# A change to a kernel

A Trainium2 kernel in raw Bass. Each change is traced through the code before it is run; then its result is given, and at the end why.

## The inputs

From the reference program:

~~~python
D_MODEL = 2048
BATCH = 1
SEQ = 512
DEPTH = 1
HEAD_DIM = 64
ATTN_HEADS = 16
ATTN_KV_HEADS = 4
ATTN_GROUP = ATTN_HEADS // ATTN_KV_HEADS
ATTN_WIDTH = ATTN_HEADS * HEAD_DIM
KV_WIDTH = ATTN_KV_HEADS * HEAD_DIM
WINDOW = 128
BLOCK = 128
RWKV_HEADS = 16
RWKV_HEAD_SIZE = 64
RWKV_WIDTH = RWKV_HEADS * RWKV_HEAD_SIZE
DECAY_RANK = 64
ICLR_RANK = 64
VRES_RANK = 32
GATE_RANK = 160
SHIFT_WIDTH = 3 * RWKV_WIDTH + DECAY_RANK + ICLR_RANK + GATE_RANK
FFN_HIDDEN = -(-8 * D_MODEL // (3 * 256)) * 256
IN_SPLITS = (ATTN_WIDTH, KV_WIDTH, KV_WIDTH, SHIFT_WIDTH, D_MODEL, D_MODEL)
N_IN = sum(IN_SPLITS)
NORM_EPS = 1e-5
LNX_EPS = 64e-5
kernel_name = 'hybrid_swa_sink_alibi_rwkv7_gated_swiglu'
_drawn_inputs = setup_inputs
def setup_inputs(seed: int = 0) -> dict:
    key = jax.random.key(seed)
    ks = jax.random.split(key, 32)
    L, D, C = DEPTH, D_MODEL, RWKV_WIDTH
    def nrm(k, shape, scale):
        return jax.random.normal(k, shape, jnp.float32) * scale
    def uni(k, shape, lo, hi):
        return jax.random.uniform(k, shape, jnp.float32, lo, hi)
    return {
        'x': nrm(ks[0], (BATCH, SEQ, D), 1.0),
        'norm_mix': 1.0 + nrm(ks[1], (L, D), 0.02),
        'norm_ffn': 1.0 + nrm(ks[2], (L, D), 0.02),
        'norm_final': 1.0 + nrm(ks[3], (D,), 0.02),
        'w_in': nrm(ks[4], (L, D, N_IN), D ** -0.5),
        'attn_sinks': nrm(ks[5], (L, ATTN_HEADS), 0.5),
        'tshift_mix': uni(ks[6], (L, SHIFT_WIDTH), 0.0, 1.0),
        'decay_up': nrm(ks[7], (L, DECAY_RANK, C), 0.1 * DECAY_RANK ** -0.5),
        'decay_bias': uni(ks[8], (L, C), -5.0, 1.0),
        'iclr_up': nrm(ks[9], (L, ICLR_RANK, C), 0.1 * ICLR_RANK ** -0.5),
        'iclr_bias': nrm(ks[10], (L, C), 0.1),
        'gate_up': nrm(ks[11], (L, GATE_RANK, C), GATE_RANK ** -0.5),
        'k_k': 0.85 + nrm(ks[12], (L, C), 0.05),
        'k_a': 1.0 + nrm(ks[13], (L, C), 0.05),
        'r_k': nrm(ks[14], (L, RWKV_HEADS, RWKV_HEAD_SIZE), 0.1),
        'lnx_w': 1.0 + nrm(ks[15], (L, C), 0.02),
        'lnx_b': nrm(ks[16], (L, C), 0.02),
        'vres_down': nrm(ks[17], (L - 1, D, VRES_RANK), D ** -0.5),
        'vres_mix': uni(ks[18], (L - 1, VRES_RANK), 0.0, 1.0),
        'vres_up': nrm(ks[19], (L - 1, VRES_RANK, C), VRES_RANK ** -0.5),
        'vres_bias': 1.0 + nrm(ks[20], (L - 1, C), 0.1),
        'w_branch_attn': nrm(ks[21], (L, ATTN_WIDTH, D), ATTN_WIDTH ** -0.5),
        'w_branch_rwkv': nrm(ks[22], (L, C, D), C ** -0.5),
        'w_out': nrm(ks[23], (L, D, D), D ** -0.5),
        'ffn_gate': nrm(ks[24], (L, D, FFN_HIDDEN), D ** -0.5),
        'ffn_up': nrm(ks[25], (L, D, FFN_HIDDEN), D ** -0.5),
        'ffn_down': nrm(ks[26], (L, FFN_HIDDEN, D), FFN_HIDDEN ** -0.5),
    }
def setup_inputs(seed=0):
    import zlib
    import numpy as np
    out = dict(_drawn_inputs(seed))
    spreads = {}
    factors = {'norm_mix': 4.288,
     'norm_ffn': 13.488,
     'norm_final': 25.405,
     'attn_sinks': 154.244,
     'decay_up': 22.786,
     'iclr_up': 4.41,
     'iclr_bias': 4.307,
     'k_k': 45.403,
     'k_a': 3.442,
     'lnx_w': 64.0,
     'lnx_b': 64.0}
    for name, (base, spread) in spreads.items():
        noise = np.random.default_rng([zlib.crc32(name.encode()), seed]).standard_normal(out[name].shape)
        drawn = base * np.exp(spread * noise) if base else spread * noise
        out[name] = __import__('jax').numpy.asarray(drawn.astype(out[name].dtype))
    for name, factor in factors.items():
        out[name] = (out[name] * factor).astype(out[name].dtype)
    return out
~~~

## The kernel

This version passes the check below. Parts that the changes do not touch are left out, as marked.

~~~python
import math
from contextlib import ExitStack
import numpy as np
import concourse.bass as bass
from concourse import mybir
P = 128
D_MODEL, T_SEQ = 2048, 512
KD = D_MODEL // P
HEADS, HD = 16, 64
KV_HEADS = 4
GROUP = HEADS // KV_HEADS
WIDTH = HEADS * HD
KV_WIDTH = KV_HEADS * HD
PAIRS = WIDTH // P
# ... lines 15 to 21 stand in the diff
DECAY_RANK, ICLR_RANK, GATE_RANK = 64, 64, 160
FFN_HIDDEN = -(-8 * D_MODEL // (3 * 256)) * 256
GROUPS_F = 4
FG = FFN_HIDDEN // P // GROUPS_F
NORM_EPS, LNX_EPS = 1e-5, 64e-5
# ... lines 27 to 41 left out
NCST = 10
UNITS = 2 * NB
ATT_FILL = ({"first": 0, "scores": 6, "probs": 4, "out": 2},
            {"first": 8, "scores": 2, "probs": 1, "out": 2})
FILL_TILE0 = (ATT_TILES, LOW0, RW0)
# ... lines 47 to 56 stand in the diff
    off += FFN0
    return g * FGRP + i * 2 + off, off % 2, g * (FGRP // 2) + i + off // 2
class Arena:
    def __init__(self, nc, at):
        self.nc, self.at = nc, at
    def __call__(self, name, shape, dt=mybir.dt.float32):
        size = int(np.prod(shape)) * (1 if dt == mybir.dt.uint8 else 4)
        t = self.nc.alloc_sbuf_tensor_at(name, [P] + list(shape), dt, offset=self.at)
        self.at += -(-size // 32) * 32
        return t
def build_layer(nc, xT, w_slots, w_ups, w_gu, w_down, norms, pair_cst, low_mu,
                sinks, consts, scan_lq, level_masks, att_cst, out):
    f32, f32r, u8 = mybir.dt.float32, mybir.dt.float32r, mybir.dt.uint8
    ALU, ACT = mybir.AluOpType, mybir.ActivationFunctionType
    AX = mybir.AxisListType.X
    MUL, ADD, SUB = ALU.mult, ALU.add, ALU.subtract
    V, A, PE = nc.vector, nc.scalar, nc.tensor
# ... lines 74 to 83 left out
    ident, ones, head_ones, head_mean, head_center = (cst[:, i, :] for i in range(5))
    norm_g = keep("norm_g", [3, KD])
    front = Arena(nc, keep.at)
# ... lines 87 to 92 left out
    start = Arena(nc, front.at)
# ... lines 94 to 96 left out
    qkv = Arena(nc, front.at)
# ... lines 98 to 100 left out
    vtok = [qkv(f"vtok{g}", [NB, P]) for g in range(STAGES)]
    assert qkv.at <= start.at
    att = Arena(nc, start.at)
# ... lines 104 to 110 left out
    rowmax, negmax, rowsum, sinkexp, rowinv = (
        [att(f"{n}{i}", [GROUP]) for i in range(2)]
        for n in ("rowmax", "negmax", "rowsum", "sinkexp", "rowinv"))
    rw = Arena(nc, front.at)
    scanlq = rw("scanlq", [T_SEQ + 3 * P])
# ... lines 116 to 123 stand in the diff
        rw(n, [T_SEQ]) for n in ("kkbuf", "kap", "tmp2", "gbuf", "bonus"))
    scratch_end = rw.at
    zq = rw("zq", [NB, 2, P])
    lq = rw("lq", [2, NB, 3, P])
    Lt = rw("Lt", [2, NB, P])
    Ln = rw("Ln", [2, NB, CHUNK])
# ... lines 130 to 136 stand in the diff
    gout = [rw(f"gout{i}", [T_SEQ]) for i in range(2)]
    back = Arena(nc, keep.at)
    M_hi, M_lo = back("M_hi", [KD, T_SEQ], f32r), back("M_lo", [KD, T_SEQ], f32r)
    late = Arena(nc, back.at)
    rstd = late("rstd", [T_SEQ])
# ... lines 142 to 149 left out
    ffn = Arena(nc, keep.at)
# ... lines 151 to 153 left out
    merged_end = keep.at + 2 * KD * T_SEQ * 4
# ... lines 155 to 157 left out
    assert ffn.at <= merged_end
    assert max(rw.at, att.at, early.at, late.at, fend.at) <= nc.sbuf_usable_end
    with ExitStack() as ctx:
        def sem(name):
            return ctx.enter_context(nc.semaphore(name))
        dense = [ctx.enter_context(nc.psum_tensor(f"dense{i}", [P, T_SEQ], f32)) for i in range(2)]
        R = [ctx.enter_context(nc.psum_tensor(f"work{i}", [P, T_SEQ], f32)) for i in range(6)]
        RX, RW, RP = (R[3], R[2]), R[4], (R[5], R[0])
        RL = (R[2], R[0])
# ... lines 167 to 190 left out
            sem("tok_done"), sem("tok_read"), sem("g_done"), sem("g_read"))
        xb_read = sem("xb_read")
        l_read = sem("l_read")
        ln_done, ln_read, lv_done, lv_read = (
            sem("ln_done"), sem("ln_read"), sem("lv_done"), sem("lv_read"))
# ... lines 196 to 201 stand in the diff
        y_done, y_ready = sem("y_done"), sem("y_ready")
        cen_done, cen_read = sem("cen_done"), sem("cen_read")
        var_done, var_read, var_root = sem("var_done"), sem("var_read"), sem("var_root")
        y_fin, y_stored = sem("y_fin"), sem("y_stored")
        gate_ready, gate_stored = sem("gate_ready"), [sem(f"gate_stored{s}") for s in range(2)]
# ... lines 207 to 223 left out
        heads = [slice(e * HD, e * HD + HD) for e in range(2)]
        assert HD == CHUNK
# ... lines 226 to 229 left out
        def by_block(ap):
            return ap.rearrange("p (t n) -> p t n", t=NB)
        def of_head(bank, e):
# ... lines 233 to 254 left out
        def _(sp):
# ... lines 256 to 295 left out
            sp.wait_ge(y_done, PAIRS)
            for h in range(PAIRS):
                end = min(2 * h + 2, KD - 1)
# ... lines 299 to 356 left out
        def _(pool):
            def low_part(ix, cols=SLOT):
                n, s, _ = ix
                pool.wait_ge(hi_ready, n + 1)
                nc.gpsimd.tensor_tensor(wlo[s][:, 0:cols], raw[s][:, 0:cols],
                                        whi[s][:, 0:cols].bitcast(f32), SUB).then_inc(lo_ready, 1)
# ... lines 363 to 392 left out
        def _(act):
            act.sem_inc(evacuated, 2)
            act.sem_inc(pt_read, 1)
            act.sem_inc(pv_read, 2)
            act.sem_inc(cen_read, 1)
            act.sem_inc(y_stored, 16)
            for s in range(2):
                act.sem_inc(gate_stored[s], 16)
                act.sem_inc(x2_stored[s], 16)
            def copy(dst, src, scale=1.0):
                return A.activation(dst, src, ACT.Copy, scale=scale)
            def split(ix, cols=SLOT):
# ... lines 405 to 408 left out
                copy(whi[s][:, 0:cols], raw[s][:, 0:cols]).then_inc(hi_ready, 1)
            act.wait_ge(norms_loaded, 16)
            def hi_part(k):
                act.wait_ge(x_loaded[k // 2], 16)
                copy(H_hi[:, k, :], X[:, k, :], norm_g[:, 0, k:k + 1]).then_inc(h_hi_ready, 1)
            def square(k):
                if k >= 4:
                    act.wait_ge(sq_used[k % 2], k // 2 - 1)
                A.activation(sq[k % 4][:], X[:, k, :], ACT.Square).then_inc(sq_ready, 1)
# ... lines 418 to 427 left out
            copy(kT[0][:], dense[0][:]).then_inc(evacuated, 1)
            split(index(0, 2, 2))
            act.wait_ge(tile_done, 2)
            copy(vT[0][:], dense[1][:]).then_inc(evacuated, 1)
            act.wait_ge(ms_ready, 1)
            A.activation(rstd1[:], rstd1[:], ACT.Sqrt).then_inc(rms_ready, 1)
            for n in range(1, ATT_TILES):
                split(index(0, 2, n + 2))
            for g in range(STAGES):
# ... lines 437 to 440 left out
                def exps(w):
# ... lines 442 to 447 left out
                    A.activation(sinkexp[w % 2][:], sinkexp[w % 2][:], ACT.Exp).then_inc(exp_done, 1)
                act.wait_ge(vt_done, g + 1)
                copy(vtok[g][:], by_block(R[0][:])).then_inc(vtok_ready, 1)
                exps(0)
                fill("first")
                for w in range(UNITS):
# ... lines 454 to 460 left out
                    copy(pT[:, 1, :], R[0][:]).then_inc(pt_read, 1)
# ... lines 462 to 474 left out
            A.activation(low[1][:], low[1][:], ACT.Sigmoid)
            A.activation(low[2][:], low[2][:], ACT.Sigmoid).then_inc(low_ready, 1)
            act.wait_ge(rw_loaded, 48)
            with act.Fori(0, PAIRS // 2) as i:
                for u in range(2):
# ... lines 480 to 483 left out
                    def gate_step(tile, k):
# ... lines 485 to 489 left out
                        A.activation(gout[tile % 2][:], gout[tile % 2][:], ACT.Sigmoid
# ... lines 491 to 498 left out
                    A.activation(grow[:], R[0][:], ACT.Sigmoid, bias=c[:, C_DB:C_DB + 1]
                                 ).then_inc(up_read, 1)
                    A.activation(icl[:], R[1][:], ACT.Sigmoid, bias=c[:, C_IB:C_IB + 1]
                                 ).then_inc(up_read, 1)
                    copy(gbuf[:], R[2][:]).then_inc(up_read, 1)
                    act.wait_ge(cum_ready, p + 1)
# ... lines 505 to 510 stand in the diff
                    front_tile(2)
                    fill("prep")
                    for bank, dst, count in ((R[1], btok, 1), (R[2], ktok, 2), (R[0], vtk, 3)):
                        act.wait_ge(tok_done, p * 3 + count)
                        copy(dst[:], by_block(bank[:])).then_inc(tok_read, 1)
                    fill("tok")
                    for w in range(2 * NB):
                        act.wait_ge(g_read, p * (2 * NB) + w + 1)
                        copy(Lt[:, w % 2, w // 2, :], g_bank(w)[:, 0:P]).then_inc(l_read, 1)
                    fill("solve")
# ... lines 521 to 528 stand in the diff
                        act.wait_ge(w1_done, p * LEVELS + level + 1)
                        copy(W1[:], R_half(RW)).then_inc(w1_read, 1)
                        act.wait_ge(x_done, p * LEVELS + level + 1)
                        for e in range(2):
                            done = copy(Xc[heads[e], :, heads[0]], of_head(RX[0], e))
# ... lines 534 to 548 stand in the diff
                    fill("u")
                    fill("state")
                    act.wait_ge(y_done, p + 1)
                    copy(csum[:], R[5][:]).then_inc(y_ready, 1)
                    fill("y")
                    act.wait_ge(cen_done, p + 1)
                    copy(kkbuf[:], R[0][:])
                    A.activation(tmp1[:], R[0][:], ACT.Square).then_inc(cen_read, 1)
                    fill("center")
                    act.wait_ge(var_read, p + 2)
                    A.activation(tmp2[:], tmp2[:], ACT.Sqrt).then_inc(var_root, 1)
            act.wait_ge(tile_done, MERGE0)
            for k in range(KD - 1):
                act.wait_ge(ystage_loaded[k // 2], 16)
                copy(H_hi[:, k, :], ystage[:, k, :]).then_inc(yb_hi, 1)
            act.wait_ge(y_fin, PAIRS)
            copy(H_hi[:, KD - 1, :], bonus[:]).then_inc(yb_hi, 1)
            with act.Fori(0, KD // 2) as i:
                for u in range(2):
# ... lines 568 to 570 left out
                    copy(tile_of(M_hi, m), mrg[u][:]).then_inc(m_hi_ready, 1)
            with act.Fori(0, KD // 2) as i:
                for u in range(2):
# ... lines 574 to 578 left out
                    A.activation(sqx[:], x2[u][:], ACT.Square).then_inc(x2sq_ready, 1)
                    copy(tile_of(H_hi, m), x2[u][:], norm_g[:, 1, bass.ds(m, 1)]).then_inc(x2_hi, 1)
            act.wait_ge(ms2_ready, 1)
            A.activation(rstd[:], rstd[:], ACT.Sqrt).then_inc(rms2_ready, 1)
            def hidden(g, t, cols):
                for u in range(2):
                    if u == 1:
                        hn = g * FG + t
                        act.wait_ge(gate_n_ready, hn + 1)
                        A.activation(gate_s[:], gate_n[:], ACT.Silu).then_inc(silu_ready, 1)
                    split(ffn_index(g, t, u + 2), cols)
                    if u == 1:
                        act.wait_ge(hid_ready, hn + 1)
                        copy(tile_of(G_hi, t), hid[:]).then_inc(g_hi_ready, 1)
            def last_square(m):
                act.wait_ge(fin_ready, m + 1)
                act.wait_ge(acc_ready, m + KD + 1)
                A.activation(fsq[:], tile_of(resid, m), ACT.Square).then_inc(fsq_ready, 1)
# ... lines 597 to 615 left out
            A.activation(rstd[:], rstd[:], ACT.Sqrt).then_inc(rms2_ready, 1)
        @block.vector
        def _(dve):
            dve.sem_inc(var_read, 1)
            dve.sem_inc(bank_read, 2)
            dve.sem_inc(acc_ready, 1)
            def fence():
                V.drain()
# ... lines 624 to 626 left out
            for k in range(KD):
                dve.wait_ge(h_hi_ready, k + 1)
                V.scalar_tensor_tensor(H_lo[:, k, :], X[:, k, :], norm_g[:, 0, k:k + 1],
                                       H_hi[:, k, :].bitcast(f32), MUL, SUB).then_inc(h_lo_ready, 1)
# ... lines 631 to 640 left out
            V.tensor_scalar(rstd1[:], R[0][:], 1.0 / D_MODEL, NORM_EPS, MUL, ADD).then_inc(ms_ready, 1)
# ... lines 642 to 647 left out
            def evacuate(dst, n, s):
                dve.wait_ge(tile_done, n + 1)
                V.tensor_tensor(dst, rstd1[:], dense[s][:], MUL).then_inc(evacuated, 1)
            def evacuate_qkv(g, j):
# ... lines 652 to 656 left out
                else:
                    dve.wait_ge(tile_done, n + 1)
                    V.scalar_tensor_tensor(qT[g][:, j - 2, :], dense[n % 2][:], HD ** -0.5, rstd1[:],
                                           MUL, MUL).then_inc(evacuated, 1)
            def shift(dst, mu, scratch=tmp1):
# ... lines 662 to 665 left out
                V.scalar_tensor_tensor(dst, scratch[:], mu, cur, MUL, ADD).then_inc(shifted, 1)
# ... lines 667 to 669 left out
            for g in range(STAGES):
# ... lines 671 to 679 left out
                def stats(w):
# ... lines 681 to 687 left out
                    for h in range(GROUP):
                        V.scalar_tensor_tensor(
# ... lines 690 to 692 left out
                            MUL, ADD)
                    fence()
                    V.tensor_reduce(rowmax[s][:], probs[s][:, :, k0:2 * BLOCK], AX, ALU.max)
                    fence()
                    sinks_e = sink[:, head0:head0 + GROUP]
                    V.tensor_tensor(rowmax[s][:], rowmax[s][:], sinks_e, ALU.max)
                    fence()
                    V.tensor_scalar(negmax[s][:], rowmax[s][:], -1.0, None, MUL)
                    V.tensor_tensor(sinkexp[s][:], sinks_e, rowmax[s][:], SUB).then_inc(stats_ready, 1)
                def normalise(w):
                    s = w % 2
                    dve.wait_ge(exp_done, g * UNITS + w + 1)
                    V.tensor_tensor(rowsum[s][:], rowsum[s][:], sinkexp[s][:], ADD)
                    fence()
                    V.reciprocal(rowinv[s][:], rowsum[s][:])
                    fence()
                    k0 = first_key(w % NB)
                    for h in range(GROUP):
                        p_h = probs[s][:, h, k0:2 * BLOCK]
                        last = V.tensor_scalar(p_h, p_h,
                                               rowinv[s][:, h:h + 1], None, MUL)
                    last.then_inc(probs_ready, 1)
                stats(0)
                fill("first")
                for w in range(UNITS):
                    normalise(w)
                    if w + 1 < UNITS:
                        stats(w + 1)
                    for place in ("scores", "probs", "out"):
# ... lines 722 to 729 stand in the diff
                    p = i * 2 + u
                    n0 = i * (2 * RW_TILES) + RW0 + u * RW_TILES
                    c = cp[u]
                    col = lambda k: c[:, k:k + 1]
                    s0 = (RW0 + u * RW_TILES) % 2
# ... lines 735 to 740 left out
                    zn, q = zq[:, :, 0, :], zq[:, :, 1, :]
# ... lines 742 to 745 left out
                    fence()
                    V.tensor_scalar(kkbuf[:], kbuf[:], col(C_KK), None, MUL)
                    fence()
                    V.tensor_tensor(tmp1[:], kkbuf[:], kkbuf[:], MUL).then_inc(ksq_ready, 1)
# ... lines 750 to 755 stand in the diff
                    V.scalar_tensor_tensor(kbuf[:], tmp2[:], 1.0, kbuf[:], ADD, MUL)
                    fence()
                    dve.wait_ge(exps_ready, p + 1)
                    V.tensor_tensor(kap[:], kbuf[:], grow[:], MUL)
                    evacuate(proj[:, 1:T_SEQ + 1], n0 + 1, 1 - s0)
                    shift(rbuf[:], col(C_MUR), csum)
                    dve.wait_ge(kn_done, p + 1)
                    V.tensor_scalar(tmp1[:], R[3][:], 1e-24, None, ALU.max).then_inc(kn_read, 1)
                    fence()
                    V.tensor_tensor(q, by_block(rbuf[:]), by_block(a_in[:]), MUL)
                    V.scalar_tensor_tensor(tmp2[:], rbuf[:], col(C_RK), kbuf[:], MUL, MUL)
                    dve.wait_ge(kn_root, p + 1)
                    V.reciprocal(tmp1[:], tmp1[:])
                    fence()
                    V.scalar_tensor_tensor(kkbuf[:], kkbuf[:], -1.0, tmp1[:], MUL, MUL)
                    fence()
                    V.tensor_tensor(zn, zn, by_block(kkbuf[:]), MUL)
                    V.scalar_tensor_tensor(tmp1[:], icl[:], -1.0, kkbuf[:], MUL, MUL)
                    fence()
                    V.tensor_tensor(icl[:], tmp1[:], grow[:], MUL).then_inc(prep_ready, 1)
                    evacuate(proj[:, 1:T_SEQ + 1], n0 + 2, s0)
                    shift(vbuf[:], col(C_MUV))
                    V.tensor_copy(Y[:].rearrange("p e t n -> p (e t) n"), wide(ident, 2 * NB))
                    fence()
                    dve.wait_ge(bonus_done, p + 1)
                    dve.wait_ge(y_stored, p * 16 + 16)
                    V.tensor_tensor(bonus[:], vbuf[:], R[3][:], MUL).then_inc(bonus_read, 1)
                    fill("prep")
                    fill("tok")
                    for t in range(NB):
# ... lines 786 to 793 stand in the diff
                    for level in range(LEVELS):
                        dve.wait_ge(x_done, p * LEVELS + level + 1)
                        for e in range(2):
                            done = V.tensor_copy(Xc[heads[e], :, heads[1]], of_head(RX[1], e))
                        done.then_inc(xb_read, 1)
                        fill("level_a")
                        for e in range(2):
                            dve.wait_ge(p2_done, p * (2 * LEVELS) + 2 * level + e + 1)
                            dve.sem_inc(p2_seen, 1)
                            mask = masks[:, P + level * HALF:P + (level + 1) * HALF]
                            V.copy_predicated(
                                second_halves(Y[:, e], level),
                                wide(mask, NB).rearrange("p t (g n) -> p t g n", n=2 << level),
                                R_half(RP[e]).rearrange("p t (g n) -> p t g n", n=2 << level)
# ... lines 808 to 831 stand in the diff
                        fill(place)
                    dve.wait_ge(var_done, p + 1)
                    V.tensor_scalar(tmp2[:], R[1][:], LNX_EPS, None, ADD).then_inc(var_read, 1)
                    dve.wait_ge(var_root, p + 1)
                    V.reciprocal(tmp1[:], tmp2[:])
                    fence()
                    V.tensor_tensor(kkbuf[:], kkbuf[:], tmp1[:], MUL)
                    fence()
                    V.tensor_scalar(kkbuf[:], kkbuf[:], col(C_LW), col(C_LB), MUL, ADD)
                    fence()
                    V.tensor_tensor(kkbuf[:], kkbuf[:], bonus[:], ADD)
                    fence()
                    V.tensor_tensor(bonus[:], kkbuf[:], gbuf[:], MUL).then_inc(y_fin, 1)
            for k in range(PAIRS, KD):
                dve.wait_ge(yb_hi, k + 1)
                V.tensor_tensor(H_lo[:, k, :], ystage[:, k, :] if k < KD - 1 else bonus[:],
                                H_hi[:, k, :].bitcast(f32), SUB).then_inc(rwkv_lo, 1)
            with dve.Fori(0, KD // 2) as i:
                for u in range(2):
# ... lines 851 to 854 left out
                    V.tensor_tensor(mtmp[:], gin[u][:, 0, :], a_bank[:], MUL)
                    dve.wait_ge(tile_done, m + MERGE0 + 1)
                    V.tensor_tensor(mrg[u][:], gin[u][:, 1, :], b_bank[:], MUL).then_inc(merge_read, 1)
                    fence()
                    V.tensor_tensor(mrg[u][:], mrg[u][:], mtmp[:], ADD).then_inc(mrg_ready, 1)
                    dve.wait_ge(m_hi_ready, m + 1)
                    V.tensor_tensor(tile_of(M_lo, m), mrg[u][:], tile_of(M_hi, m).bitcast(f32), SUB
                                    ).then_inc(m_lo_ready, 1)
            V.memset(sqacc[:], 0.0)
            with dve.Fori(0, KD // 2) as i:
                for u in range(2):
                    m = i * 2 + u
                    bank = dense[(OUT0 + u) % 2]
# ... lines 868 to 870 left out
                    V.tensor_tensor(x2[u][:], xin[u][:], bank[:], ADD).then_inc(bank_read, 1)
                    V.drain().then_inc(x2_ready, 1)
                    dve.wait_ge(x2sq_ready, m + 1)
                    V.tensor_tensor(sqacc[:], sqacc[:], sqx[:], ADD).then_inc(acc_ready, 1)
# ... lines 875 to 879 left out
            V.tensor_scalar(rstd[:], R[2][:], 1.0 / D_MODEL, NORM_EPS, MUL, ADD).then_inc(ms2_ready, 1)
# ... lines 881 to 883 left out
            def hidden_tiles(g):
                with dve.Fori(0, FG) as t:
# ... lines 886 to 888 left out
                    V.tensor_tensor(gate_n[:], rstd[:], dense[s][:], MUL).then_inc(bank_read, 1)
                    V.drain().then_inc(gate_n_ready, 1)
                    dve.wait_ge(tile_done, n + 2)
                    V.tensor_tensor(hid[:], rstd[:], dense[1 - s][:], MUL).then_inc(bank_read, 1)
                    fence()
                    dve.wait_ge(silu_ready, hn + 1)
                    V.tensor_tensor(hid[:], hid[:], gate_s[:], MUL).then_inc(hid_ready, 1)
# ... lines 896 to 913 left out
            def last_down(i, u, add=True):
                down_tile(GROUPS_F - 1, i, u)
                V.drain().then_inc(fin_ready, 1)
                if add:
                    dve.wait_ge(fsq_ready, i * 2 + u + 1)
                    V.tensor_tensor(facc[:], facc[:], fsq[:], ADD).then_inc(acc_ready, 1)
# ... lines 920 to 925 left out
            V.tensor_scalar(rstd[:], R[2][:], 1.0 / D_MODEL, NORM_EPS, MUL, ADD).then_inc(ms2_ready, 1)
# ... lines 927 to 929 left out
            for m in range(KD):
                V.scalar_tensor_tensor(resid[:, m, :], resid[:, m, :], norm_g[:, 2, m:m + 1], rstd[:],
                                       MUL, MUL).then_inc(out_ready, 1)
        @block.tensor
        def _(pe):
            pe.sem_inc(pt_done, 2)
            pe.sem_inc(pv_done, 1)
            pe.sem_inc(ups_done, 2)
# ... lines 938 to 970 left out
            for g in range(STAGES):
# ... lines 972 to 998 left out
                for w in range(UNITS):
# ... lines 1000 to 1009 left out
                    for half in seen:
                        bank = (R[5], R[0])[half]
# ... lines 1012 to 1024 left out
            with pe.Fori(0, PAIRS // 2) as i:
                for u in range(2):
# ... lines 1027 to 1053 left out
                    PE.matmul(R[3][:], head_ones, tmp1[:], start=True, stop=True).then_inc(kn_done, 1)
# ... lines 1055 to 1057 left out
                    PE.matmul(R[3][:], head_ones, tmp2[:], start=True, stop=True).then_inc(bonus_done, 1)
# ... lines 1059 to 1068 left out
                    for t in range(NB):
                        for e in range(2):
                            w = 2 * t + e
                            bank = g_bank(w)
                            if w >= 4:
                                pe.wait_ge(l_read, p * (2 * NB) + w - 3)
                            tok = slice(t * P, (t + 1) * P)
# ... lines 1076 to 1080 left out
                    pe.wait_ge(g_read, (p + 1) * (2 * NB))
                    pe.wait_ge(l_read, (p + 1) * (2 * NB))
# ... lines 1083 to 1092 left out
                    pe.wait_ge(ln_read, (p + 1) * 2)
                    for level in range(LEVELS):
                        for e in range(2):
                            if level:
                                pe.wait_ge(p2_read, p * (2 * LEVELS) + 2 * level - 1 + e)
                            for t in range(NB):
                                done = PE.matmul(RW[heads[e], t * HALF:(t + 1) * HALF], Ln[:, e, t, :],
                                                 second_halves(Y[:, e, t, :], level),
# ... lines 1101 to 1103 left out
                            for t in range(NB):
                                at = (e * NB + t) * CHUNK
                                for c in range(2):
                                    rows = heads[c]
                                    done = PE.transpose(RX[c][0:CHUNK, at:at + CHUNK],
                                                        Y[rows, e, t, rows], ident[rows, rows])
                        done.then_inc(x_done, 1)
                        fill("level_a")
# ... lines 1112 to 1114 left out
                        for e in range(2):
                            for t in range(NB):
                                if level < LEVELS - 1 or e + t == 0:
                                    done = PE.matmul(RP[e][:, t * HALF:(t + 1) * HALF],
                                                     Xc[heads[e], t, :], W1[heads[e], t, :],
                                                     start=True, stop=True)
                                    continue
                                for lo in (0, CHUNK):
                                    mid, c0 = lo + CHUNK // 2, t * HALF + lo // 2
                                    done = PE.matmul(RP[e][lo:mid, c0:c0 + CHUNK // 2],
                                                     Xc[heads[e], t, lo:mid],
                                                     W1[heads[e], t, lo // 2:mid - lo // 2],
                                                     start=True, stop=True)
# ... lines 1128 to 1163 stand in the diff
                    PE.matmul(R[0][:], head_center, csum[:], start=True, stop=True).then_inc(cen_done, 1)
                    fill("center")
                    pe.wait_ge(cen_read, p + 2)
                    PE.matmul(R[1][:], head_mean, tmp1[:], start=True, stop=True).then_inc(var_done, 1)
            pe.wait_ge(evacuated, MERGE0 + 2)
# ... lines 1169 to 1194 left out
            def later_tile(ix, ks=KD, hi=H_hi, lo=H_lo):
# ... lines 1196 to 1198 left out
                steps(s, dense[s], range(ks), 0, ks - 1, hi, lo).then_inc(tile_done, 1)
            def tile_as_ready(ix, ready, count, depth=KD, hi=H_hi, lo=H_lo):
# ... lines 1201 to 1206 left out
                steps(s, dense[s], [depth - 1], 0, depth - 1, hi, lo).then_inc(tile_done, 1)
# ... lines 1208 to 1219 left out
            PE.matmul(R[2][:], ones, sqacc[:], start=True, stop=True).then_inc(ss2_done, 1)
# ... lines 1221 to 1233 left out
            PE.matmul(R[2][:], ones, fsq[:], start=False, stop=True).then_inc(ss2_done, 1)
# ... lines 1235 to 1237 left out
def _shape_constants():
# ... lines 1239 to 1244 left out
    lq_mask = np.stack([same & (t >= s), same & (t > s), same & (t >= s)], 1).astype(np.float32)
# ... lines 1246 to 1261 left out
def kernel(**inputs):
# ... lines 1263 to 1266 left out
    at = np.cumsum([0, WIDTH, KV_WIDTH, KV_WIDTH, WIDTH, WIDTH, WIDTH, DECAY_RANK, ICLR_RANK,
# ... lines 1268 to 1317 left out
~~~

## The check

Each version is built for the chip and then run in the instruction-level simulator with its race detector on. The run must end, and the outputs must be finite and agree with the reference within bounds. A version can fail by a data race, a semaphore race, a deadlock, NaN or inf, wrong values, a read of memory that it has not written, or a refusal by the build. The simulator fills memory that was never written with NaN and refuses most reads of bytes that still belong to an earlier tile. The race detector takes semaphore waits and drains, with what follows from them, as order. Queue order serves between TensorE's matmuls and transposes, except in the row-tile case below; on another engine it does not order a compute instruction's write after an earlier compute instruction's read, whatever the distance. It also counts as data races, when nothing orders them, two engines on one PSUM bank and 32-partition quadrant, reads included; two matmuls from different row tiles of one tiling mode into one bank and quadrant; and two Pool instructions in which different Q7 cores both read or both write the same 16 partitions, the cores being counted from each operand's start partition. A wait on an engine's compute instruction covers its earlier compute instructions. Most reads of SBUF or PSUM bytes last written under another tensor's name are refused, padding included.

## Change 1, to the kernel above

~~~diff
--- before.py
+++ after.py
@@ -15,7 +15,6 @@
 BLOCK = 128
 NB = T_SEQ // BLOCK
 CHUNK = 64
-CHUNKS = T_SEQ // CHUNK
 LEVELS = 5
 HALF = P // 2
 LAMBDA = math.exp(-0.5)
@@ -47,10 +46,11 @@
 for _g in range(STAGES):
     assert (UNITS * (sum(ATT_FILL[_g].values()) - ATT_FILL[_g]["first"]) + ATT_FILL[_g]["first"]
             == (FILL_TILE0[_g + 1] - FILL_TILE0[_g]) * KD)
-FILL = {"prep": 2, "tok": 2, "solve": 2, "level_a": 2, "level_b": 1, "rhs": 2, "u": 2, "state": 1,
-        "y": 1, "center": 2}
+FILL = {"prep": 4, "tok": 3, "solve": 2, "level_a": 2, "level_b": 1, "join_a": 2, "join_b": 2,
+        "rhs": 3, "u": 3, "state": 2, "y": 2, "center": 2}
 assert (FILL["prep"] + FILL["tok"] + FILL["solve"] + LEVELS * (FILL["level_a"] + FILL["level_b"])
-        + CHUNKS * (FILL["rhs"] + FILL["u"] + FILL["state"]) + FILL["y"] + FILL["center"]) == 4 * KD
+        + FILL["join_a"] + FILL["join_b"] + NB * (FILL["rhs"] + FILL["u"] + FILL["state"])
+        + FILL["y"] + FILL["center"]) == 4 * KD
 def index(i, per, off):
     return i * per + off, off % 2, i * (per // 2) + off // 2
 def ffn_index(g, i, off):
@@ -116,8 +116,10 @@
     scan_mask = scanlq[:, 0:T_SEQ]
     lq_mask = scanlq[:, T_SEQ:T_SEQ + 3 * P]
     masks = rw("masks", [P + LEVELS * HALF], u8)
+    lq_keep = rw("lq_keep", [3 * P], u8)
     cp_all = rw("cp_all", [PAIRS, NCST])
     cp = [rw(f"cp{i}", [NCST]) for i in range(2)]
+    middle, carry = rw("middle", [NB]), rw("carry", [NB])
     kbuf, rbuf, vbuf = (rw(n, [T_SEQ]) for n in ("kbuf", "rbuf", "vbuf"))
     grow, csum, a_in, icl = (rw(n, [T_SEQ]) for n in ("grow", "csum", "a_in", "icl"))
     kkbuf, kap, tmp2, gbuf, bonus = (
@@ -130,7 +132,10 @@
     Y = rw("Y", [2, NB, P])
     masks_f32 = Y[:].rearrange("p e t n -> p (e t n)")[:, 0:P + LEVELS * HALF]
     Xc = Lt[:, 0]
+    join_x = Lt[0:CHUNK, 0].rearrange("p t n -> p (t n)")
+    join_w = Lt[0:CHUNK, 1].rearrange("p t n -> p (t n)")
     W1 = rw("W1", [NB, HALF])
+    Lcross = rw("Lcross", [2, NB, CHUNK])
     btok, ktok, vtk = (rw(n, [NB, P]) for n in ("btok", "ktok", "vtk"))
     lv, rhs, utok = (rw(n, [NB, P]) for n in ("lv", "rhs", "utok"))
     S, SA = rw("S", [P]), rw("SA", [P])
@@ -196,6 +201,8 @@
         x_done, x_read, w1_done, w1_read = (
             sem("x_done"), sem("x_read"), sem("w1_done"), sem("w1_read"))
         p2_done, p2_seen, p2_read = sem("p2_done"), sem("p2_seen"), sem("p2_read")
+        join_w_done, join_x_done, join_done = sem("join_w_done"), sem("join_x_done"), sem("join_done")
+        join_w_read, join_x_read, join_read = sem("join_w_read"), sem("join_x_read"), sem("join_read")
         m1_done, rhs_ready, m2_done, u_ready = (
             sem("m1_done"), sem("rhs_ready"), sem("m2_done"), sem("u_ready"))
         m3_done, s_ready, sa_ready = sem("m3_done"), sem("s_ready"), sem("sa_ready")
@@ -505,6 +512,7 @@
                     A.activation(a_in[:], csum[:], ACT.Exp, scale=-LAMBDA)
                     A.activation(zq[:, :, 0, :], zq[:, :, 0, :], ACT.Exp, scale=-LAMBDA)
                     A.activation(grow[:], csum[:], ACT.Exp, scale=LAMBDA).then_inc(exps_ready, 1)
+                    A.activation(carry[:], carry[:], ACT.Exp, scale=-LAMBDA)
                     front_tile(1)
                     act.wait_ge(kn_read, p + 1)
                     A.activation(tmp1[:], tmp1[:], ACT.Sqrt).then_inc(kn_root, 1)
@@ -521,8 +529,9 @@
                     for e in range(2):
                         act.wait_ge(ln_done, p * 2 + e + 1)
                         for c in heads:
-                            done = copy(Ln[c, e], by_block(RL[e][c, :])[:, :, c])
-                        done.then_inc(ln_read, 1)
+                            copy(Ln[c, e], by_block(RL[e][c, :])[:, :, c])
+                        copy(Lcross[heads[1], e], by_block(RL[e][heads[1], :])[:, :, heads[0]]
+                             ).then_inc(ln_read, 1)
                     act.wait_ge(lv_done, p + 1)
                     copy(lv[:], by_block(R[1][:])).then_inc(lv_read, 1)
                     for level in range(LEVELS):
@@ -534,15 +543,19 @@
                         done.then_inc(x_read, 1)
                         fill("level_a")
                         fill("level_b")
-                    for n in range(CHUNKS):
-                        t, lo = n // 2, CHUNK * (n % 2)
-                        if n + 1 < CHUNKS:
-                            end = n * CHUNK + CHUNK - 1
-                            act.wait_ge(s_ready, p * CHUNKS + n + 1)
-                            copy(SA[:], S[:], a_in[:, end:end + 1]).then_inc(sa_ready, 1)
-                        act.wait_ge(m2_done, p * CHUNKS + n + 1)
-                        copy(utok[lo:lo + CHUNK, t, :], R[3][lo:lo + CHUNK, 0:P]).then_inc(u_ready, 1)
-                        if n:
+                    act.wait_ge(join_w_done, p + 1)
+                    copy(join_w, R[4][0:CHUNK, :]).then_inc(join_w_read, 1)
+                    act.wait_ge(join_x_done, p + 1)
+                    copy(join_x, R[3][0:CHUNK, :]).then_inc(join_x_read, 1)
+                    fill("join_a")
+                    fill("join_b")
+                    for t in range(NB):
+                        if t + 1 < NB:
+                            act.wait_ge(s_ready, p * NB + t + 1)
+                            copy(SA[:], S[:], carry[:, t:t + 1]).then_inc(sa_ready, 1)
+                        act.wait_ge(m2_done, p * NB + t + 1)
+                        copy(utok[:, t, :], R[3][:, 0:P]).then_inc(u_ready, 1)
+                        if t:
                             fill("u")
                             fill("state")
                         fill("rhs")
@@ -722,8 +735,11 @@
                         fill(place)
             dve.wait_ge(rw_loaded, 48)
             V.tensor_copy(masks[:], masks_f32)
-            V.memset(rhs[:], 0.0)
-            V.memset(utok[:], 0.0)
+            V.memset(by_block(scan_mask)[:, :, CHUNK:CHUNK + 1], 1.0)
+            V.memset(lq_mask[0:CHUNK, :].rearrange("p (a n) -> p a n", a=3)[:, :, CHUNK:P], 1.0)
+            V.memset(lq[:], 0.0)
+            fence()
+            V.tensor_copy(lq_keep[:], lq_mask)
             fence()
             with dve.Fori(0, PAIRS // 2) as i:
                 for u in range(2):
@@ -750,6 +766,15 @@
                     dve.wait_ge(up_read, p * 3 + 3)
                     V.tensor_tensor_scan(csum[:], scan_mask, grow[:], 0.0, MUL, ADD)
                     fence()
+                    at_middle = by_block(csum[:])[:, :, CHUNK - 1:CHUNK]
+                    V.tensor_copy(middle[:].unsqueeze(2), at_middle)
+                    fence()
+                    V.tensor_tensor(by_block(csum[:]), by_block(csum[:]),
+                                    middle[:].unsqueeze(2).to_broadcast([P, NB, P]), SUB)
+                    fence()
+                    V.tensor_tensor(carry[:, 0:NB - 1].unsqueeze(2),
+                                    by_block(csum[:])[:, 0:NB - 1, P - 1:P],
+                                    middle[:, 1:NB].unsqueeze(2), ADD)
                     V.tensor_tensor(zn, by_block(csum[:]), by_block(grow[:]), SUB).then_inc(cum_ready, 1)
                     V.tensor_scalar(tmp2[:], icl[:], 1.0, col(C_KA), SUB, MUL)
                     fence()
@@ -786,8 +811,8 @@
                         for e in range(2):
                             bank = g_bank(2 * t + e)
                             dve.wait_ge(g_done, p * (2 * NB) + 2 * t + e + 1)
-                            V.tensor_tensor(lq[:, e, t].rearrange("p a b -> p (a b)"),
-                                            bank[:, P:4 * P], lq_mask, MUL)
+                            V.copy_predicated(lq[:, e, t].rearrange("p a b -> p (a b)"), lq_keep[:],
+                                              bank[:, P:4 * P])
                             V.copy_predicated(Y[:, e, t, :], masks[:, 0:P], bank[:, 0:P]
                                               ).then_inc(g_read, 1)
                     fill("solve")
@@ -808,24 +833,28 @@
                             ).then_inc(p2_read, 1)
                         fill("level_b")
                     V.memset(S[:], 0.0).then_inc(s_ready, 1)
-                    for n in range(CHUNKS):
-                        t, lo = n // 2, CHUNK * (n % 2)
-                        dve.wait_ge(m1_done, p * CHUNKS + n + 1)
-                        if n == 0:
+                    fill("join_a")
+                    dve.wait_ge(join_done, p + 1)
+                    V.tensor_copy(Y[heads[0]].rearrange("p e t n -> p (e t) n")[:, :, heads[1]],
+                                  R[5][heads[0], :].rearrange("p (g n) -> p g n", n=CHUNK)
+                                  ).then_inc(join_read, 1)
+                    fill("join_b")
+                    for t in range(NB):
+                        dve.wait_ge(m1_done, p * NB + t + 1)
+                        if t == 0:
                             dve.wait_ge(lv_read, p + 1)
-                        V.tensor_tensor(rhs[lo:lo + CHUNK, t, :], lv[lo:lo + CHUNK, t, :],
-                                        R[2][lo:lo + CHUNK, 0:P], ADD).then_inc(rhs_ready, 1)
-                        if n:
+                        V.tensor_tensor(rhs[:, t, :], lv[:, t, :], R[2][:, 0:P], ADD
+                                        ).then_inc(rhs_ready, 1)
+                        if t:
                             fill("u")
                             fill("state")
                         fill("rhs")
-                        if n + 1 < CHUNKS:
-                            end = n * CHUNK + CHUNK - 1
-                            dve.wait_ge(m3_done, p * (CHUNKS - 1) + n + 1)
-                            dve.wait_ge(sa_ready, p * (CHUNKS - 1) + n + 1)
+                        if t + 1 < NB:
+                            dve.wait_ge(m3_done, p * (NB - 1) + t + 1)
+                            dve.wait_ge(sa_ready, p * (NB - 1) + t + 1)
                             for e in range(2):
                                 d = slice(e * HD, e * HD + HD)
-                                last = V.scalar_tensor_tensor(S[d, d], R[4][d, d], a_in[d, end:end + 1],
+                                last = V.scalar_tensor_tensor(S[d, d], R[4][d, d], carry[d, t:t + 1],
                                                               SA[d, d], MUL, ADD)
                             last.then_inc(s_ready, 1)
                     for place in ("u", "state", "y", "center"):
@@ -1128,36 +1157,58 @@
                             done.then_inc(p2_done, 1)
                         fill("level_b")
                     pe.wait_ge(p2_read, (p + 1) * (2 * LEVELS))
-                    for n in range(CHUNKS):
-                        t, lo = n // 2, CHUNK * (n % 2)
-                        here = slice(lo, lo + CHUNK)
-                        pe.wait_ge(s_ready, p * CHUNKS + n + 1)
-                        PE.matmul(R[2][here, 0:P], zq[:, t, 0, here], S[:], start=True, stop=True
+                    first, second = heads
+                    for e in range(2):
+                        for t in range(NB):
+                            at = slice((e * NB + t) * CHUNK, (e * NB + t + 1) * CHUNK)
+                            done = PE.matmul(R[4][first, at], Lcross[second, e, t, :],
+                                             Y[second, e, t, second], start=True, stop=True)
+                    done.then_inc(join_w_done, 1)
+                    for e in range(2):
+                        for t in range(NB):
+                            at = slice((e * NB + t) * CHUNK, (e * NB + t + 1) * CHUNK)
+                            done = PE.transpose(R[3][first, at], Y[first, e, t, first],
+                                                ident[first, first])
+                    done.then_inc(join_x_done, 1)
+                    fill("join_a")
+                    pe.wait_ge(join_w_read, p + 1)
+                    pe.wait_ge(join_x_read, p + 1)
+                    for g in range(2 * NB):
+                        at = slice(g * CHUNK, (g + 1) * CHUNK)
+                        done = PE.matmul(R[5][first, at], join_x[:, at], join_w[:, at],
+                                         start=True, stop=True)
+                    done.then_inc(join_done, 1)
+                    fill("join_b")
+                    pe.wait_ge(join_read, p + 1)
+                    for t in range(NB):
+                        pe.wait_ge(s_ready, p * NB + t + 1)
+                        PE.matmul(R[2][:, 0:P], zq[:, t, 0, :], S[:], start=True, stop=True
                                   ).then_inc(m1_done, 1)
-                        PE.matmul(R[5][:, t * P + lo:t * P + lo + CHUNK], S[:], zq[:, t, 1, here],
-                                  start=(n % 2 == 0), stop=False, skip_group_check=True)
+                        PE.matmul(R[5][:, t * P:(t + 1) * P], S[:], zq[:, t, 1, :],
+                                  start=True, stop=False, skip_group_check=True)
                         fill("rhs")
-                        pe.wait_ge(rhs_ready, p * CHUNKS + n + 1)
+                        pe.wait_ge(rhs_ready, p * NB + t + 1)
                         for e in range(2):
-                            done = PE.matmul(R[3][here, heads[e]], Y[:, e, t, here],
-                                             rhs[:, t, heads[e]], start=True, stop=True)
+                            done = PE.matmul(R[3][:, heads[e]], Y[:, e, t, :], rhs[:, t, heads[e]],
+                                             start=True, stop=True)
                         done.then_inc(m2_done, 1)
                         fill("u")
-                        pe.wait_ge(u_ready, p * CHUNKS + n + 1)
-                        if n + 1 < CHUNKS:
-                            PE.matmul(R[4][:, 0:P], btok[here, t, :], utok[here, t, :],
+                        pe.wait_ge(u_ready, p * NB + t + 1)
+                        if t + 1 < NB:
+                            PE.matmul(R[4][:, 0:P], btok[:, t, :], utok[:, t, :],
                                       start=True, stop=False)
-                            PE.matmul(R[4][:, 0:P], ktok[here, t, :], vtk[here, t, :],
+                            PE.matmul(R[4][:, 0:P], ktok[:, t, :], vtk[:, t, :],
                                       start=False, stop=True).then_inc(m3_done, 1)
-                        if n % 2:
-                            for e in range(2):
-                                dst = R[5][heads[e], t * P:(t + 1) * P]
-                                PE.matmul(dst, utok[:, t, heads[e]], lq[:, e, t, 0, :],
-                                          start=False, stop=False, skip_group_check=True)
-                                done = PE.matmul(dst, vtk[:, t, heads[e]], lq[:, e, t, 2, :],
-                                                 start=False, stop=True, skip_group_check=True)
-                            if n + 1 == CHUNKS:
-                                done.then_inc(y_done, 1)
+                        for e in range(2):
+                            PE.matmul(R[5][heads[e], t * P:(t + 1) * P], utok[:, t, heads[e]],
+                                      lq[:, e, t, 0, :], start=False, stop=False,
+                                      skip_group_check=True)
+                        for e in range(2):
+                            done = PE.matmul(R[5][heads[e], t * P:(t + 1) * P], vtk[:, t, heads[e]],
+                                             lq[:, e, t, 2, :], start=False, stop=True,
+                                             skip_group_check=True)
+                        if t + 1 == NB:
+                            done.then_inc(y_done, 1)
                         fill("state")
                     fill("y")
                     pe.wait_ge(y_ready, p + 1)
~~~

### Trace

1. Hunks in order.
   - Constants: `CHUNKS` goes; `FILL` and its assert are rewritten.
   - Arena `rw`: new `lq_keep` (u8), `middle`, `carry` ([NB] each) and `Lcross`; `join_x`/`join_w` are views of `Lt`.
   - Six join semaphores.
   - ACT: an Exp over `carry[:]`; `Lcross` copies; join copies from R[4] and R[3]; the state loop runs over NB.
   - DVE setup: the memsets of `rhs` and `utok` go; `scanlq` is edited; `lq` is zeroed; `lq_keep` is written.
   - DVE prep: `middle`, a recentred `csum`, and `carry`.
   - DVE `lq`: predicated copy instead of a multiply.
   - DVE state loop: join into `Y`; `S` is updated with `carry`.
   - PE: join matmuls into R[4], R[3], R[5]; state loop over 128-token blocks.

2. Fill sum. 4+3+2 = 9; levels 5·(2+1) = 15, giving 24; joins 2+2, giving 28; 4·(3+3+2) = 32, giving 60; 2+2 more gives 64 = 4·KD. ACT and DVE run `rhs` at t=0, then `u`, `state`, `rhs` for t=1..3, and `u`, `state` after the loop. That is four of each, in PE's order, so the assert holds.

3. Setup on DVE. `scan_mask` column 64 of every block becomes 1.0, so the scan resets only every 128 tokens. `lq_mask[0:CHUNK]`, columns 64:128 of each of three parts, becomes 1.0: source in the first half, target in the second, the causal cross part. The `fence()` drains before `V.tensor_copy(lq_keep[:], lq_mask)`, and a second fence precedes the loop. `lq` is zeroed once, and the same kept positions are rewritten every pair, so the masked ones stay zero. `rhs` and `utok` lose their zeros: does anything read an unwritten half? `rhs[:, t, :]` and `utok[:, t, :]` are now written on all 128 partitions before each block's use, which closes it.

4. `middle`. `V.tensor_copy(middle[:].unsqueeze(2), at_middle)` writes all four columns from columns 63 of the blocks, after a fence behind the scan. Another fence separates it from the broadcast subtract, and one more follows before `csum` is read again.

5. `carry`. The only DVE write is
   `V.tensor_tensor(carry[:, 0:NB - 1].unsqueeze(2), by_block(csum[:])[:, 0:NB - 1, P - 1:P], middle[:, 1:NB].unsqueeze(2), ADD)`.
   With NB = 512/128 = 4 it writes columns 0, 1, 2. The reader on ACT is
   `A.activation(carry[:], carry[:], ACT.Exp, scale=-LAMBDA)`, which reads columns 0 to 3. Is column 3 written anywhere first? `carry` is a name introduced by this diff, so unchanged lines outside the printed parts do not use it. The diff's other uses are `copy(SA[:], S[:], carry[:, t:t + 1])` and `carry[d, t:t + 1]`, both reads with t at most 2. No memset of `carry` is among the setup lines. Column 3 is therefore read at p = 0 before any write under this name.

6. What bytes are there? `rw` begins at `front.at`, as do `start` and `qkv`. Before `carry` come scanlq 896·4 = 3584, masks 288, lq_keep 384, cp_all 320, two cp of 64 and middle 32 (16 padded): offset 4736 from `front.at`. Column 3 is at 4748..4751 per partition. Whether an earlier arena stored data there is in left-out lines. Either it did, and the bytes were last written under another tensor's name, or it did not, and they are the simulator's NaN fill. Both are reads of bytes this tensor never wrote.

7. Does the result matter? exp of that column lands in `carry[:, 3]`, which no block consumes: `if t + 1 < NB` stops at t = 2. The output would be unharmed if the read were tolerated. The check refuses the read itself, so being unused does not close it.

8. Order of `carry` otherwise. DVE's write precedes the `zn` instruction that increments `cum_ready`, and ACT waits for `cum_ready`, so columns 0..2 are ordered. DVE's later read follows `sa_ready`. The rewrite in the next pair comes after many drains and after ACT's last `sa_ready`. No race appears.

9. Join banks. R[4] is RW: its last contents were copied to `W1`, and R[3] is RX[0], copied to `Xc`, both before the final-level products. R[5] is RP[0], and PE waits `p2_read` at (p+1)·10. PE then writes R[4] (row tile at 64), R[3] (rows at 0) and R[5] (rows at 0), three separate banks. Could `join_x` overwrite `Xc` while PE reads it? ACT waits `join_x_done`, an increment on a later TensorE instruction; the Trainium skill states that matmuls complete in program order. `join_w` in `Lt[:, 1]` is likewise after `join_w_done`.

10. Reuse of R[3], R[4] and R[5] in the block loop. PE has waited for `join_w_read`, `join_x_read` and `join_read`. DVE writes `Y` rows 0:64, columns 64:128, while PE's join transposes used only rows and columns 0:64. Each p adds one to each join semaphore, matching the waits at p + 1.

11. Block loop counts. `s_ready`: one from the memset plus three updates = 4 = NB per pair. `m3_done` and `sa_ready`: 3 each. `m1_done`, `rhs_ready`, `m2_done`, `u_ready`: 4 each. For p = 1, t = 0, `s_ready` ≥ 5 is the next memset. R[4] is rewritten at t = 1 only after a `u_ready` that follows `s_ready` 2, so after DVE's read.

12. R[5] accumulation. `start=True` for each block clears the bank's written-bits, but block t's later `start=False` products come before block t+1's start, and earlier blocks are already complete; only bits are cleared, not data. The second e loop adds onto the same quadrants with bits set.

13. Numbers. Within a block the recentred cumulative sum stays within about 64·0.607 = 39 in the exponent either way, so each factor is below e^39; products stay under fp32's limit near e^88 with moderate operands. Predicated copy also avoids multiplying a large value by zero. The carry formula, block end minus its middle plus the next middle, is consistent with `S` being held relative to each block's middle.

14. Weighing. Synchronisation, fills, banks and algebra close. The certain fault on every schedule is the first Exp over all four columns of `carry` when only three are written; it is met at p = 0 and stands ahead of any value check. The forecast is a refused read of unwritten or foreign bytes, with a NaN report the nearest alternative.

Verdict before the run: it reads memory that it has not written, or goes out of bounds (chance of passing: 8 in 100).

### Result

The version read memory that it had not written, or went out of bounds.

~~~text
RuntimeError: Attempt to read data for sbuf tensor carry_107 (id: 64) accessed memory that's potentially conflicting with
  - qT0_75 (line 64, 
~~~

## Trying a fix

Step 5 found it: the refused tensor `carry_107` is `carry`, whose column 3 the full-width Exp reads unwritten. The message, cut after "line 64,", names `qT0_75` as the conflicting tensor. The repair must limit the Exp to the three written columns.

~~~diff
--- before.py
+++ after.py
@@ -513,5 +513,5 @@
                     A.activation(zq[:, :, 0, :], zq[:, :, 0, :], ACT.Exp, scale=-LAMBDA)
                     A.activation(grow[:], csum[:], ACT.Exp, scale=LAMBDA).then_inc(exps_ready, 1)
-                    A.activation(carry[:], carry[:], ACT.Exp, scale=-LAMBDA)
+                    A.activation(carry[:, 0:NB - 1], carry[:, 0:NB - 1], ACT.Exp, scale=-LAMBDA)
                     front_tile(1)
                     act.wait_ge(kn_read, p + 1)
~~~

The Exp now reads exactly columns 0, 1 and 2, which DVE writes before `cum_ready`; later readers stop at the same column. No count, space total or order changes. The remaining risk is a fault the refusal hid: the early memset of `lq` against attention buffers, the join banks, or values under the wider exponent range. The printed waits and algebra close, so a pass is likelier. Chance of passing: 78 in 100.

The patched version passed the check.

The run confirms that the read of column 3 was the fault and shows no second fault behind it; the patched version was not run on a chip. The patch cures it: the read is gone, nothing of the change is given up and no order is added. "must limit the Exp to the three written columns" is too strict: writing all four columns of `carry` before the Exp would remove the fault too.

## Why change 1 failed

The deciding rule is in the check's own text: most reads of bytes last written under another tensor's name are refused, padding included, and this Exp's read is one of them, although its result is not used. Before the change there was no `carry`: ACT and DVE took the decay from single columns of `a_in`, which `A.activation(a_in[:], csum[:], ACT.Exp, scale=-LAMBDA)` had filled whole. On a chip only an unused value would be affected, since the Exp works element by element (not run on a chip).

The trace in hindsight. The forecast was right, and step 5 decided it. Step 6 is false in "masks 288": P + LEVELS * HALF = 128 + 5·64 = 448 bytes. Hence "offset 4736" should be 3584 + 448 + 384 + 320 + 128 + 32 = 4896, and "4748..4751" should be 4908..4911. The finding does not depend on these. The result settles step 6's open choice: the bytes belonged to another tensor, rather than being NaN fill. The first run stopped at this read, so it did not test steps 8 to 13 to the end; the patched version changes only the width of the Exp and passed, so the check found no race, deadlock or wrong value in that code. The pass does not measure the exponent bounds of step 13.

To carry over. When a change adds a buffer, compare the bytes written with the bytes each operation reads; for most reads, a column that no consumer needs still has to be written or left out of the read.
